# A change to a kernel

A Trainium2 kernel in raw Bass. Each change is traced through the code before it is run; then its result is given, and at the end why.

## The inputs

From the reference program:

~~~python
D_MODEL = 1024
BATCH = 1
SEQ = 256
DEPTH = 1
N_META = 16
BLOCK = 128
PAD_FRONT = BLOCK - N_META
HEAD_DIM = 64
FOX_HEADS = 8
SWA_Q_HEADS = 8
SWA_KV_HEADS = 2
WINDOW = 128
N_BUCKETS = 32
MAX_DISTANCE = 128
D_FF = 2816
EPS = 1e-6
NEG = -1e30
FORGET_BIAS_INIT = 2.0
FOX_W = FOX_HEADS * HEAD_DIM
SWA_QW = SWA_Q_HEADS * HEAD_DIM
SWA_KVW = SWA_KV_HEADS * HEAD_DIM
D_IN = 3 * FOX_W + FOX_HEADS + SWA_QW + 2 * SWA_KVW + 2 * D_MODEL
CHUNK = 64
CONV_CH = D_MODEL // 2
CONV_WIDTH = 31
RET_HEADS = 8
RET_DV = (D_MODEL // 2) // RET_HEADS
RET_DK = RET_DV // 2
D_MIX = CONV_CH + RET_HEADS * RET_DV
N_MEM = 256
XATTN_HEADS = 4
XATTN_HEAD_DIM = D_MODEL // XATTN_HEADS
D_FF_2 = 4 * D_MODEL
ROPE_BASE = 10000.0
IN_SPLITS = (CONV_CH, CONV_CH, RET_HEADS * RET_DK, RET_HEADS * RET_DK, RET_HEADS * RET_DV, RET_HEADS * RET_DV)
D_IN_2 = sum(IN_SPLITS)
_drawn_inputs = setup_inputs
def setup_inputs(seed=0):
    out = dict(first_inputs(seed))
    for name, value in second_inputs(seed + 1).items():
        if name != "x":
            out[name + "_2"] = value
    return out
def setup_inputs(seed=0):
    import zlib
    import numpy as np
    out = dict(_drawn_inputs(seed))
    spreads = {}
    factors = {'forget_bias': 2.85,
     'swa_q_norm': 4.727,
     'swa_k_norm': 5.326,
     'swa_sinks': 8.0,
     'norm_mix_w_2': 3.348,
     'conv_b_2': 3.731,
     'conv_ln_w_2': 6.958,
     'conv_ln_b_2': 7.993,
     'ret_gn_w_2': 8.0,
     'norm_xattn_w_2': 8.0,
     'norm_mem_w_2': 8.0,
     'norm_mlp_w_2': 12.037}
    for name, (base, spread) in spreads.items():
        noise = np.random.default_rng([zlib.crc32(name.encode()), seed]).standard_normal(out[name].shape)
        drawn = base * np.exp(spread * noise) if base else spread * noise
        out[name] = __import__('jax').numpy.asarray(drawn.astype(out[name].dtype))
    for name, factor in factors.items():
        out[name] = (out[name] * factor).astype(out[name].dtype)
    return out
~~~

## The kernel

This version passes the check below. Parts that the changes do not touch are left out, as marked.

~~~python
from contextlib import ExitStack
import numpy as np
import concourse.bass as bass
from concourse import mybir
F32 = mybir.dt.float32
F32R = mybir.dt.float32r
I32 = mybir.dt.int32
ALU = mybir.AluOpType
ACT = mybir.ActivationFunctionType
AX = mybir.AxisListType
P = 128
D = 1024
KT = D // P
HALF = KT // 2
NX = 256
META = 16
T = NX + META
SEG = P + META
# ... lines 19 to 23 left out
HEADS = 8
HD = 64
# ... lines 26 to 28 left out
BUCKETS = 32
CONV = 512
TAPS = 31
XH_DIM = 256
XHEADS = 4
RDK = 32
RING = 4
LEAD = 3
WARM = 13
WIDE = 11
PHASES = [
    ("f1in", 2 * FT, KT, 2 * FT, 4), ("f1out", 2 * KT, WIDE, KT, 2),
    ("mix", 35, KT, 35, 3), ("branch", KT, KT, 2 * KT, 4), ("wo", KT, KT, KT, 4),
# ... lines 42 to 46 left out
V_FOXQ, V_FOXK, V_SWAQ, V_SWAK, V_FBIAS, V_FREQ, V_CONVB, V_LNW, V_LNB, V_GNW, V_SINK = (
# ... lines 48 to 53 left out
def plan():
# ... lines 55 to 59 left out
    need = [max([p + 1 for p in range(g) if banks[p] == b], default=0) for g, b in enumerate(banks)]
    return first, sizes, banks, need
def build(nc, io):
    first, sizes, banks, need = plan()
    C = len(sizes)
    counts = {name: n for name, n, *_ in PHASES}
    plain = range(first["memk"][0], first["memk"][0] + KT)
    def splits(c, like=None):
        at = c if like is None else like
        assert at not in plain
        return c + 1 - (len(plain) if at > plain[0] else 0)
    ctx = ExitStack()
    with ctx:
# ... lines 73 to 75 left out
        def place(name, shape, dt=F32, at=None):
            size = int(np.prod(shape[1:])) * 4
            size = (size + 31) // 32 * 32
            where = top[0] if at is None else at[0]
            t = nc.alloc_sbuf_tensor_at(name, shape, dt, offset=where)
            if at is None:
                top[0] += size
            else:
                at[0] += size
                assert at[0] <= nc.sbuf_usable_end, (name, at[0])
            return t
# ... lines 87 to 93 left out
        ident = place("ident", [P, P])
# ... lines 95 to 113 left out
        at = [area]
        hid2 = place("hid2", [P, 2 * F2T * NX], F32R, at)
        at = [area]
        oy2 = place("oy2", [P, 16, 2, NX], F32R, at)
        qn = place("qn", [P, 8, NX], F32, at)
# ... lines 119 to 125 stand in the diff
        rel = place("rel", [P, HEADS, SEG + T], F32, at)
        att = place("att", [P, 2, SEG + T], F32, at)
# ... lines 128 to 138 stand in the diff
        fexp = place("fexp", [HEADS, T], F32, at)
        fmin = place("fmin", [HEADS, T], F32, at)
        flog = place("flog", [HEADS, T], F32, at)
        fones = place("fones", [HEADS, T], F32, at)
        cum = place("cum", [HEADS, T], F32, at)
# ... lines 144 to 148 left out
        at = [area]
# ... lines 150 to 172 left out
        at = [glu_at]
        qx = place("qx", [P, KT, NX], F32, at)
        at = [v2_at]
        vmem = place("vmem", [P, 2, D], F32, at)
        at = [decay_at]
# ... lines 178 to 180 left out
        at = [area + 2 * F2T * NX * 4]
# ... lines 182 to 185 left out
        at = [area]
        outb = place("outb", [P, KT, NX], F32, at)
        ps = [ctx.enter_context(nc.psum_tensor(f"bank{i}", [P, 512], F32)) for i in range(8)]
# ... lines 189 to 208 left out
        ones_set, mask_set = sem("ones_set"), sem("mask_set")
        angle_step = sem("angle_step")
        ffs = {f: {s: sem(f"{f}_{s}") for s in ("silu", "prod", "hhi", "hlo")} for f in ("f1", "f2")}
# ... lines 212 to 216 left out
        v_tr, v_copied = sem("v_tr"), sem("v_copied")
# ... lines 218 to 221 left out
        at_s, at_bias, at_max, at_neg, at_exp, at_sum, at_inv, at_norm = (
            sem(s) for s in ("at_s", "at_bias", "at_max", "at_neg", "at_exp", "at_sum", "at_inv", "at_norm"))
        at_tr, at_pt, at_pv, o_hi, o_lo = (sem(s) for s in ("at_tr", "at_pt", "at_pv", "o_hi", "o_lo"))
# ... lines 225 to 271 left out
        def split_hi(act, c0, per, i, j):
            static = isinstance(i, int)
            c = c0 + per * i + j
            if static and (c >= C or c in plain):
                return
            s = (c if static else c0 + j) % RING
            tiles = sizes[c] if static else sizes[c0 + per + j]
            act.wait_ge(w_in[s], (c // RING + 1) * 16 if static else (per // RING * i + ((c0 + j) // RING + 1)) * 16)
            if not (static and c < RING):
                act.wait_ge(pe_done, c - (RING - 1))
            nc.scalar.activation(whi[:, s, 0:tiles * P], raw[:, s, 0:tiles * P], ACT.Copy).then_inc(w_hi, 1)
        def split_lo(dve, c0, per, i, j):
            static = isinstance(i, int)
            c = c0 + per * i + j
            if static and (c >= C or c in plain):
                return
            s = (c if static else c0 + j) % RING
            tiles = sizes[c] if static else sizes[c0 + per + j]
            dve.wait_ge(w_hi, splits(c, None if static else c0 + per + j))
            nc.vector.tensor_tensor(wlo[:, s, 0:tiles * P], raw[:, s, 0:tiles * P], whi[:, s, 0:tiles * P],
                                    ALU.subtract).then_inc(w_lo, 1)
# ... lines 293 to 299 left out
        def strip(out, s, tiles, rhs, start=True, stop=True, at=0, before=None, begin=0, end=None):
            for t in range(begin, tiles if end is None else end):
# ... lines 302 to 304 left out
                hi, lo, both = rhs(t)
                first, last = start and t == 0, stop and t == tiles - 1
                if both is None:
                    nc.tensor.matmul(out, whi[:, s, w], hi, start=first, stop=False)
                    nc.tensor.matmul(out, whi[:, s, w], lo, start=False, stop=False)
                    mm = nc.tensor.matmul(out, wlo[:, s, w], hi, start=False, stop=last)
                else:
                    nc.tensor.matmul(out, whi[:, s, w], both, start=first, stop=False)
                    mm = nc.tensor.matmul(out[:, 0:NX], wlo[:, s, w], hi, start=False, stop=last)
            return mm
        def token_sums(out, src, toks, cols, start, stop):
            n = cols.shape[-1]
            for b, tok in enumerate(toks):
                mm = nc.tensor.matmul(out[:, b * n:(b + 1) * n], src[:, tok:tok + P], cols, start=start and b == 0,
                                      stop=stop and b == len(toks) - 1)
            return mm
        def spread(out, values, toks):
            for b, tok in enumerate(toks):
                mm = nc.tensor.transpose(out[:, tok:tok + P], values[:, b:b + 1].to_broadcast([P, P]), ident[:, :])
# ... lines 324 to 402 left out
        def pe_ff_in(pe, name, n, width):
            c0, g0 = first[name]
            rhs = x_rhs("all" if width == T else "packed")
            def body(i, edge):
                for j in range(4):
                    head = edge and i == 0 and j == 0
# ... lines 409 to 419 left out
        def act_ff_in(act, name, n, width):
            c0, g0 = first[name]
            f = ffs[name[:2]]
            def body(i, edge):
                for j in range(4):
# ... lines 425 to 431 left out
                    else:
                        act.wait_ge(f["prod"], u + 1)
                        nc.scalar.activation(hid(0, u, width), hd[:, 0:width], ACT.Copy).then_inc(f["hhi"], 1)
            bodies(act, counts[name], 4, body)
        def dve_ff_in(dve, name, n, width):
            c0, g0 = first[name]
            f = ffs[name[:2]]
            def hidden_lo(u):
                dve.wait_ge(f["hhi"], u + 1)
                nc.vector.tensor_tensor(hid(1, u, width), hd[:, 0:width], hid(0, u, width),
                                        ALU.subtract).then_inc(f["hlo"], 1)
            def body(i, edge):
                for j in range(4):
                    head = edge and i == 0 and j == 0
                    if head:
                        split_lo(dve, c0, 4, i, j + LEAD)
# ... lines 448 to 451 left out
                    if j % 2 == 0:
                        nc.vector.tensor_tensor(tg[:, 0:width], out, rstd[:, 0:width], ALU.mult).then_inc(acc_free, 1)
                        if not head:
# ... lines 455 to 461 left out
                    if not head:
                        split_lo(dve, c0, 4, i, j + LEAD)
            bodies(dve, counts[name], 4, body)
            hidden_lo(FT - 1)
        halves = {"wo": 0, "f2out": KT, "wo2": 2 * KT, "xo": 3 * KT, "down": 4 * KT}
        def pe_residual(pe, name, cpm, width, rhs, ready, late=0):
# ... lines 468 to 475 left out
            def head():
                outs = []
                for j in range(2):
                    pe.wait_ge(w_lo, splits(c0 + j))
                    outs.append(start_group(pe, g0, mpb, 0, j)[:, 0:T if width == T else 2 * NX])
                    one(outs[j], j, end=tiles - late, before=None if j else ready)
                for j in range(2):
                    one(outs[j], j, begin=tiles - late, before=None if j else ready).then_inc(pe_done, 1)
            def body(i, edge):
                opening = edge and i == 0
                if opening and late:
                    head()
# ... lines 488 to 494 left out
            bodies(pe, counts[name], per, body)
        def act_residual(act, name, n, full, cpm, prep=True):
# ... lines 497 to 499 left out
            def body(i, edge):
                for j in range(per):
                    split_hi(act, c0, per, i, j + LEAD)
# ... lines 503 to 506 left out
            bodies(act, counts[name], per, body)
        def dve_residual(dve, name, n, full, cpm, scale, prep=True):
# ... lines 509 to 512 left out
            def body(i, edge):
                for j in range(per):
                    if j % cpm == cpm - 1:
# ... lines 516 to 519 left out
                        if full:
                            nc.vector.scalar_tensor_tensor(res_tile(k, full), flat_or_two(out, full), scale,
                                                           res_tile(k, full), ALU.mult, ALU.add).then_inc(acc_free, 1)
                        else:
                            nc.vector.scalar_tensor_tensor(res_tile(k, full), two(out[:, 0:NX]), scale,
                                                           res_tile(k, full), ALU.mult, ALU.add).then_inc(res_half, 1)
                            dve.wait_ge(res_half, k + (halves[name] + 1))
                            nc.vector.scalar_tensor_tensor(res_tile(k, full), two(out[:, NX:2 * NX]), scale,
                                                           res_tile(k, full), ALU.mult, ALU.add).then_inc(acc_free, 1)
# ... lines 529 to 533 left out
                    split_lo(dve, c0, per, i, j + LEAD)
                    if j % cpm == cpm - 1 and not last:
                        if prep:
                            dve_prep(dve, n, k, full)
                        dve_square(dve, n, k, full, m % 2)
            bodies(dve, counts[name], per, body)
# ... lines 540 to 546 stand in the diff
                return kn[:, t, :], T, V_FOXK
            if t < 8:
                return qn[:, t - 4, :], NX, V_FOXQ
# ... lines 550 to 558 stand in the diff
            wide = q < 5 or q == 9 or V_FIRST <= q < GATES
            rhs = x_rhs("all" if wide else "x")
            strip(out[:, 0:T if wide else NX], (mc + q) % RING, KT, rhs,
                  before=wait_x(pe, N_MIX) if q == 0 else None).then_inc(pe_done, 1)
        def pe_mix(pe):
# ... lines 564 to 580 stand in the diff
            if q == 0:
                pe_stat(pe, N_MIX, True)
            if q == 1:
                pe_norm(pe, N_MIX, True)
            if 4 <= q < 4 + QKT:
                t = q - 4
                pe.wait_ge(qk_r, t + 1)
                if t:
                    pe.wait_ge(qk_n, t)
                for b, tok in enumerate(blocks(qk_tile(t)[1])):
                    mm = nc.tensor.transpose(ps[6][:, tok:tok + P], qk_wide[:, t % 2, b * P:(b + 1) * P], ident[:, :])
                mm.then_inc(qk_bc, 1)
            if 3 <= q < 3 + QKT:
                t = q - 3
                pe.wait_ge(qk_sq, t + 1)
                if t:
                    pe.wait_ge(qk_sd, t)
                token_sums(ps[7], sq[:, t % 2, :], blocks(qk_tile(t)[1]), head_cols, True, True).then_inc(qk_ss, 1)
            if q == 6:
                pe.wait_ge(rel_const, 32)
                pe.wait_ge(table_set, 1)
                pe.wait_ge(norm_r, N_MIX + 1)
                nc.tensor.matmul(ps[4][0:HEADS, 0:REL_X], table[:, :], onehot[:, 0:REL_X], start=True, stop=True)
                nc.tensor.matmul(ps[5][0:HEADS, 0:REL_M], table[:, :], onehot[:, REL_X:], start=True,
                                 stop=True).then_inc(rel_mm, 1)
            if q == 8:
                pe.wait_ge(f_dve, 6)
                pe.wait_ge(rel_row, 2)
                for tt, tok in enumerate((0, SEG)):
                    mm = nc.tensor.matmul(ps[5][:, tt * HEADS:(tt + 1) * HEADS], cum[:, tok:tok + P],
                                          ident[0:HEADS, 0:HEADS], start=True, stop=True)
                mm.then_inc(cq_mm, 1)
            if V_FIRST < q <= GATES:
                t = q - 1 - V_FIRST
                pe.wait_ge(acc_free, mg + q)
# ... lines 616 to 682 stand in the diff
            if q == 1:
                act.wait_ge(acc_free, mg + 1)
                nc.scalar.activation(fabs[:, :], fa[:, :], ACT.Abs,
                                     bias=vecs[0:HEADS, V_FBIAS:V_FBIAS + 1]).then_inc(f_act, 1)
                act.wait_ge(f_act, 1)
                nc.scalar.activation(fexp[:, :], fabs[:, :], ACT.Exp, scale=-1.0).then_inc(f_act, 1)
                act.wait_ge(f_act, 2)
                nc.scalar.activation(flog[:, :], fexp[:, :], ACT.Ln, bias=ones[0:HEADS, 0:1]).then_inc(f_act, 1)
            if 3 <= q < 3 + QKT:
                t = q - 3
                dst, width, _ = qk_tile(t)
                act.wait_ge(acc_free, mg + t + 2)
                if t >= 2:
                    act.wait_ge(qk_ss, t - 1)
                nc.scalar.activation(sq[:, t % 2, 0:width], dst, ACT.Square).then_inc(qk_sq, 1)
            if 4 <= q < 4 + QKT:
                t = q - 4
                n = 2 * len(blocks(qk_tile(t)[1]))
                is_q = qk_tile(t)[2] in (V_FOXQ, V_SWAQ)
                act.wait_ge(qk_ss, t + 1)
                if t >= 2:
                    act.wait_ge(qk_r, t - 1)
                nc.scalar.activation(qk_root[:, t % 2, 0:n], ps[7][:, 0:n], ACT.Sqrt,
                                     bias=epsc[:, 1:2] if is_q else epsc[:, 0:1],
                                     scale=1.0 if is_q else 1.0 / HD).then_inc(qk_sd, 1)
            if q == 7:
                act.wait_ge(rel_mm, 1)
                nc.scalar.activation(relrow[:, 0:REL_X], ps[4][0:HEADS, 0:REL_X], ACT.Copy).then_inc(rel_row, 1)
                nc.scalar.activation(relrow[:, REL_X:], ps[5][0:HEADS, 0:REL_M], ACT.Copy).then_inc(rel_row, 1)
            if V_FIRST + 2 <= q <= GATES + 1:
                t = q - 2 - V_FIRST
# ... lines 714 to 737 stand in the diff
            dve.wait_ge(vec_in, 16)
            for q in range(STEP0):
                if q == 0:
                    split_lo(dve, mc, 1, q, LEAD)
                    dve_norm(dve, N_MIX, True)
                if 4 <= q < 4 + QKT:
# ... lines 744 to 748 left out
                    nc.vector.reciprocal(qk_inv[:, t % 2, 0:n], qk_root[:, t % 2, 0:n]).then_inc(qk_inv_set, 1)
                    dve.wait_ge(qk_inv_set, t + 1)
                    nc.vector.tensor_copy(qk_wide[:, t % 2, 0:n * HD].rearrange("p (n d) -> p n d", d=HD),
                                          qk_inv[:, t % 2, 0:n].unsqueeze(2).to_broadcast([P, n, HD])).then_inc(qk_r, 1)
                if 5 <= q < 5 + QKT:
                    t = q - 5
                    dst, width, col = qk_tile(t)
                    dve.wait_ge(qk_bc, t + 1)
                    nc.vector.scalar_tensor_tensor(dst, dst, vecs[:, col:col + 1], ps[6][:, 0:width], ALU.mult,
                                                   ALU.mult).then_inc(qk_n, 1)
                dve_mix_read(dve, q)
                if q == 0:
                    dve_forget_min(dve)
                if q == 2:
                    dve_forget_scan(dve)
                if q == 9:
                    dve.wait_ge(cq_mm, 1)
# ... lines 766 to 786 stand in the diff
            if q == 0:
                nc.vector.tensor_tensor(fa[:, :], out[0:HEADS, 0:T], rstd[0:HEADS, 0:T], ALU.mult).then_inc(acc_free, 1)
            elif q <= QKT:
                dst, width, _ = qk_tile(q - 1)
                if width == T:
                    nc.vector.tensor_tensor(dst, out[:, 0:T], rstd[:, 0:T], ALU.mult).then_inc(acc_free, 1)
                else:
                    nc.vector.tensor_tensor(two(dst), two(out[:, 0:NX]), seg(rstd[:, :]), ALU.mult).then_inc(acc_free, 1)
            elif q < GATES:
                t = q - V_FIRST
                if t >= 2:
                    dve.wait_ge(v_tr, t - 1)
                nc.vector.tensor_tensor(vt[:, t % 2, :], out[:, 0:T], rstd[:, 0:T], ALU.mult).then_inc(acc_free, 1)
            else:
                if q == GATES:
                    dve.wait_ge(rel_out, 16)
                    dve.wait_ge(ck_out, 16)
                nc.vector.tensor_tensor(two(gate[:, q - GATES, :]), two(out[:, 0:NX]), seg(rstd[:, :]),
                                        ALU.mult).then_inc(acc_free, 1)
        def dve_forget_min(dve):
            dve.wait_ge(acc_free, mg + 1)
            nc.vector.tensor_scalar(fmin[:, :], fa[:, :], vecs[0:HEADS, V_FBIAS:V_FBIAS + 1], 0.0, ALU.add,
                                    ALU.min).then_inc(f_dve, 1)
            nc.vector.memset(fones[:, :], 1.0).then_inc(f_dve, 1)
        def dve_forget_scan(dve):
            dve.wait_ge(f_act, 3)
            dve.wait_ge(f_dve, 2)
            nc.vector.tensor_tensor(fa[:, :], flog[:, :], fmin[:, :], ALU.subtract).then_inc(f_dve, 1)
            dve.wait_ge(f_dve, 3)
            nc.vector.tensor_tensor_scan(cum[:, P:SEG], fones[:, P:SEG], fa[:, P:SEG], 0.0, ALU.mult,
                                         ALU.add).then_inc(f_dve, 1)
            dve.wait_ge(f_dve, 4)
            nc.vector.tensor_tensor_scan(cum[:, 0:P], fones[:, 0:P], fa[:, 0:P], cum[:, SEG - 1:SEG], ALU.mult,
                                         ALU.add).then_inc(f_dve, 1)
            dve.wait_ge(f_dve, 5)
# ... lines 822 to 829 stand in the diff
                    dve.wait_ge(ck_in, 16)
                    dve.wait_ge(mask_set, 4)
                    dve.wait_ge(qk_n, QKT)
                nc.vector.scalar_tensor_tensor(bm[:, 0:SEG], ckb[:, h, 0:SEG], cq[:, h:h + 1], mask[:, 0:SEG],
                                               ALU.add, ALU.add).then_inc(at_bias, 1)
                nc.vector.scalar_tensor_tensor(bm[:, SEG:], ckb[:, h, :], cq[:, HEADS + h:HEADS + h + 1],
                                               mask[:, SEG:], ALU.add, ALU.add).then_inc(at_bias, 1)
                dve.wait_ge(at_bias, 2 * u + 2)
                bias, least = bm[:, :], (-3.0e38, -3.0e38)
            else:
# ... lines 840 to 864 stand in the diff
                pe.wait_ge(w_lo, splits(bc + m))
                for br in range(2):
                    out = start_group(pe, bg, 2, m, br)
                    if m == 0:
                        pe.wait_ge(o_lo, 4 * br + 4)
                    mm = strip(out[:, 0:NX], (bc + m) % RING, 4, rows_rhs(oy2, 4 * br), at=4 * br)
                mm.then_inc(pe_done, 1)
        def act_branch(act):
            for m in range(KT):
                split_hi(act, bc, 1, m, LEAD)
                if m == 0:
                    act.wait_ge(acc_free, mg + counts["mix"])
# ... lines 877 to 879 left out
                nc.scalar.activation(oy2[:, 8 + m, 0, :], hd[:, 0:NX], ACT.Copy).then_inc(y_hi, 1)
        def dve_branch(dve):
            def low(m):
                dve.wait_ge(y_hi, m + 1)
                nc.vector.tensor_tensor(oy2[:, 8 + m, 1, :], hd[:, 0:NX], oy2[:, 8 + m, 0, :], ALU.subtract).then_inc(y_lo, 1)
            for m in range(KT):
# ... lines 886 to 889 left out
                for br, dst in enumerate((tg, tu)):
# ... lines 891 to 895 left out
                nc.vector.tensor_tensor(hd[:, 0:NX], tg[:, 0:NX], tu[:, 0:NX], ALU.add).then_inc(y_step, 1)
                if m == KT - 1:
                    low(m)
                split_lo(dve, bc, 1, m, LEAD)
# ... lines 900 to 902 left out
        STEPS = counts["mixb"] + counts["memk"]
# ... lines 904 to 913 left out
        def pe_mixb(pe):
            for q in range(STEPS):
# ... lines 916 to 921 left out
                if q < 20:
                    rhs = x_rhs("packed")
                    mm = strip(out[:, 0:NX], s, KT, rhs, before=wait_x(pe, N_MIXB) if q == 0 else None)
                else:
                    if q == 20:
                        pe.wait_ge(m_scaled, KT)
                    for t in range(KT):
                        mm = nc.tensor.matmul(out[:, 0:NX], raw[:, s, t * P:(t + 1) * P], mem[:, t, :], start=t == 0,
                                              stop=t == KT - 1)
                mm.then_inc(pe_done, 1)
# ... lines 932 to 949 left out
                if RV < q <= RV + 4:
# ... lines 951 to 955 left out
                    for tt in range(2):
                        mm = nc.tensor.transpose(ps[3][:, NX + tt * P:NX + (tt + 1) * P], src[:, tt * P:(tt + 1) * P],
                                                 ident[:, :])
                    mm.then_inc(rv_tr, 1)
                if q >= RET0:
                    pe_retention(pe, q - RET0)
                if q == LN0 + 1:
                    pe.wait_ge(conv_step, 4 * TAPS)
                    pe.wait_ge(ra_dec, HEADS)
                    for t in range(4):
                        mm = nc.tensor.matmul(ps[4][:, 0:NX], ones[:, :], cy[:, t, :], start=t == 0, stop=t == 3)
                    mm.then_inc(ln_mu, 1)
                if q == LN0 + 2:
                    for t in range(4):
                        pe.wait_ge(ln_sq, t + 1)
                        mm = token_sums(ps[5], csq[:, t, :], blocks(NX), one_col, t == 0, t == 3)
# ... lines 972 to 975 left out
        def pe_retention(pe, r):
# ... lines 977 to 1002 left out
            if r >= 6 and r % 2 == 0 and (r - 6) // 2 < 4:
# ... lines 1004 to 1006 left out
                for b, tok in enumerate(blocks(NX)):
                    for h in range(2):
                        v = col_inv[:, 1, 2 * b + h:2 * b + h + 1].to_broadcast([P, HD])
                        mm = nc.tensor.matmul(ps[7][h * HD:(h + 1) * HD, NX + tok:NX + tok + P], v, ident[:, :],
# ... lines 1011 to 1075 left out
        def act_conv_out(act):
            for t in range(4):
                act.wait_ge(ln_n, t + 1)
                nc.scalar.activation(cy[:, t, :], cy[:, t, :], ACT.Silu,
                                     bias=vecs[:, V_LNB + t:V_LNB + t + 1]).then_inc(ln_z, 1)
# ... lines 1081 to 1268 left out
        def pe_xturn(pe, h):
# ... lines 1270 to 1273 left out
            for t in range(2):
                for qt in range(2):
                    mm = nc.tensor.transpose(ps[6][:, t * NX + qt * P:t * NX + (qt + 1) * P],
                                             p[:, qt * NX + t * P:qt * NX + (t + 1) * P], ident[:, :])
            mm.then_inc(xs_tr, 1)
        def pe_xvalues(pe, h):
# ... lines 1280 to 1283 left out
            for dt in range(2):
                col = h * XH_DIM + dt * P
                for t in range(2):
                    mm = nc.tensor.matmul(ps[7][:, dt * NX:(dt + 1) * NX], vmem[:, t, col:col + P],
# ... lines 1288 to 1307 left out
        def act_xexp(act, h):
            s = xsmall[:, h, :]
            act.wait_ge(xs_neg, h + 1)
            for qt in range(2):
                nc.scalar.activation(xatt[:, h, qt * NX:(qt + 1) * NX], ps[4 + h % 2][:, qt * NX:(qt + 1) * NX],
                                     ACT.Exp, bias=s[:, 2 + qt:3 + qt], scale=XH_DIM ** -0.5,
                                     accum_out=s[:, 4 + qt:5 + qt]).then_inc(xs_exp, 1)
# ... lines 1315 to 1368 left out
        def pe_up(pe):
            rhs = x_rhs("packed")
            def body(i, edge):
                for j in range(4):
                    pe.wait_ge(w_lo, splits(uc + 4 * i + j, uc + j))
                    out = start_group(pe, ug, 4, i, j)
                    head = edge and i == 0 and j == 0
# ... lines 1376 to 1391 left out
        def dve_up(dve):
            def low(u):
                dve.wait_ge(up_hhi, u + 1)
                nc.vector.tensor_tensor(hid(1, u, NX), hd[:, 0:NX], hid(0, u, NX), ALU.subtract).then_inc(up_hlo, 1)
            def body(i, edge):
                for j in range(4):
                    head = edge and i == 0 and j == 0
# ... lines 1399 to 1411 left out
                    if not head:
                        split_lo(dve, uc, 4, i, j + LEAD)
# ... lines 1414 to 1418 left out
        def _(sp):
# ... lines 1420 to 1422 left out
            for name, n, tiles, *_ in PHASES:
# ... lines 1424 to 1451 left out
        def _(pool):
            nc.gpsimd.memset(ones[:, :], 1.0).then_inc(ones_set, 1)
            nc.gpsimd.memset(epsc[:, 0:1], EPS).then_inc(ones_set, 1)
            nc.gpsimd.memset(epsc[:, 1:2], HD * EPS).then_inc(ones_set, 1)
            steps = 0
            for m in range(HALF):
# ... lines 1458 to 1463 left out
                if m:
                    pool.wait_ge(pool_sq, steps)
                    nc.gpsimd.tensor_tensor(sg[:, 0:T], sg[:, 0:T], hd[:, 0:T], ALU.add).then_inc(pool_sq, 1)
# ... lines 1467 to 1481 left out
            for period, bits in ((512 * np.pi, 10), (2 * np.pi, 15)):
                done(nc.gpsimd.tensor_scalar(turns[:, :], angle[:, :], float(1.0 / period), magic, ALU.mult, ALU.add))
                done(nc.gpsimd.tensor_scalar(turns[:, :], turns[:, :], -magic, None, ALU.add))
                rest = float(period)
                for p in range(3):
# ... lines 1487 to 1490 left out
                    done(nc.gpsimd.tensor_tensor(angle[:, :], angle[:, :], part[:, :], ALU.subtract))
            done(nc.gpsimd.tensor_scalar(angle[:, :], angle[:, :], 3.1415925, -3.1415925, ALU.min, ALU.max))
            assert step[0] == ANGLE_STEPS
            pool.wait_ge(pe_done, mc)
            nc.gpsimd.memset(table[:, :], NEG).then_inc(table_set, 1)
            pool.wait_ge(table_set, 1)
            pool.dma_start(table[0:BUCKETS, :], io["rel_table"]).then_inc(rel_const, 16)
            pool.dma_start(onehot[:, :], io["onehot"]).then_inc(rel_const, 16)
            nc.gpsimd.memset(mask[:, :], 0.0).then_inc(mask_set, 1)
            pool.wait_ge(mask_set, 1)
            for n, lo in enumerate((0, 2 * SEG)):
# ... lines 1502 to 1508 stand in the diff
            pool.dma_start(ckb[:, :, :], bass.AP(cum_dram, 0, [[0, P], [T, HEADS], [1, T]])).then_inc(ck_in, 16)
            pool.wait_ge(rel_row, 2)
            pool.dma_start(rel_dram.ap(), relrow[:, :]).then_inc(rel_out, 16)
            pool.wait_ge(rel_out, 16)
            rel_row_size = REL_X + REL_M
# ... lines 1514 to 1516 left out
            for col, n, start in ((0, P, 255), (P, META, REL_X + 255), (SEG, P, 127), (SEG + P, META, REL_X + 127),
                                  (2 * SEG, P, 255)):
                src = bass.AP(rel_wide, start, [[HEADS * rel_row_size - 1, P], [rel_row_size, HEADS], [1, n]])
                pool.dma_start(rel[:, :, col:col + n], src).then_inc(rel_in, 16)
# ... lines 1521 to 1525 left out
        def _(act):
# ... lines 1527 to 1530 left out
            act.dma_start(ident[:, :], io["ident"]).then_inc(ident_in, 16)
# ... lines 1532 to 1535 left out
            nc.scalar.activation(whi[:, 0, 0:HALF * P], raw[:, 0, 0:HALF * P], ACT.Copy).then_inc(head_hi, 1)
            act.wait_ge(gain_in, 16)
            for part in range(4):
# ... lines 1539 to 1541 left out
                if part == 0:
                    act.wait_ge(w_in[0], 16)
                    nc.scalar.activation(whi[:, 0, HALF * P:KT * P], raw[:, 0, HALF * P:KT * P],
                                         ACT.Copy).then_inc(w_hi, 1)
            split_hi(act, 0, 1, 1, 0)
            for m in range(HALF, KT):
                if m == HALF + 3:
                    split_hi(act, 0, 1, 2, 0)
# ... lines 1550 to 1566 left out
        def _(dve):
            dve.wait_ge(head_hi, 1)
            nc.vector.tensor_tensor(wlo[:, 0, 0:HALF * P], raw[:, 0, 0:HALF * P], whi[:, 0, 0:HALF * P],
                                    ALU.subtract).then_inc(head_lo, 1)
            dve.wait_ge(gain_in, 16)
            for m in range(KT):
                dve_prep(dve, N_F1, m, True)
                if m == 1:
                    dve.wait_ge(w_hi, 1)
                    nc.vector.tensor_tensor(wlo[:, 0, HALF * P:KT * P], raw[:, 0, HALF * P:KT * P],
                                            whi[:, 0, HALF * P:KT * P], ALU.subtract).then_inc(w_lo, 1)
            split_lo(dve, 0, 1, 1, 0)
            for k in range(3):
                if k == 2:
                    split_lo(dve, 0, 1, 2, 0)
# ... lines 1582 to 1584 left out
                nc.vector.tensor_tensor(sqsum[:, 0:T], sqsum[:, 0:T], sq[:, (k + 1) % 2, 0:T], ALU.add).then_inc(sq_added, 1)
            dve.wait_ge(pool_sq, 7)
            dve.wait_ge(sq_added, 3)
            nc.vector.tensor_tensor(sqsum[:, 0:T], sqsum[:, 0:T], sg[:, 0:T], ALU.add).then_inc(sq_added, 1)
# ... lines 1589 to 1608 left out
        def _(pe):
# ... lines 1610 to 1632 left out
def shape_constants():
    eye = np.eye(P, dtype=np.float32)
    block = np.kron(np.eye(2), np.ones((HD, HD))).astype(np.float32)
    half = RDK // 2
# ... lines 1637 to 1643 left out
    def bucket(d):
        small = BUCKETS // 2
# ... lines 1646 to 1664 left out
def kernel(**inputs):
# ... lines 1666 to 1694 left out
    x, meta = a["x"][0], a["meta_tokens"]
# ... lines 1696 to 1718 left out
    got = run(nc, [arrays], core_ids=[0]).results[0]["out"]
    return np.ascontiguousarray(got.transpose(2, 1, 0).reshape(1, NX, D))
~~~

## The check

Each version is built for the chip and then run in the instruction-level simulator with its race detector on. The run must end, and the outputs must be finite and agree with the reference within bounds. A version can fail by a data race, a semaphore race, a deadlock, NaN or inf, wrong values, a read of memory that it has not written, or a refusal by the build. The simulator fills memory that was never written with NaN and refuses most reads of bytes that still belong to an earlier tile.

## Change 1, to the kernel above

~~~diff
--- before.py
+++ after.py
@@ -119,7 +119,7 @@
         kn = place("kn", [P, 5, T], F32, at)
         v0 = place("v0", [P, 640], F32, at)
         v1 = place("v1", [P, 640], F32, at)
-        vm = place("vm", [META, 640], F32, at)
+        vm = place("vm", [HD + META, 640], F32, at)
         gate_at = at[0]
         gate = place("gate", [P, 16, NX], F32, at)
         ckb = place("ckb", [P, HEADS, T], F32, at)
@@ -128,11 +128,10 @@
         mask = place("mask", [P, SEG + T], F32, at)
         cq = place("cq", [P, 16], F32, at)
         qk_wide = place("qk_wide", [P, 2, 6 * HD], F32, at)
-        small = place("small", [P, 2, 12], F32, at)
+        small = place("small", [P, 24], F32, at)
         at = [work_at]
         bm = place("bm", [P, SEG + T], F32, at)
-        pts = place("pts", [P, 2, 384], F32, at)
-        ptm = place("ptm", [META, 2, NX], F32, at)
+        pts = place("pts", [P, 2, 512], F32, at)
         at = [gate_at]
         fa = place("fa", [HEADS, T], F32, at)
         fabs = place("fabs", [HEADS, T], F32, at)
@@ -540,7 +539,7 @@
         mc, mg = first["mix"]
         QKT = 13
         V_FIRST, GATES = 14, 19
-        UNITS = 16
+        PAIRS = 8
         STEP0 = 18
         def qk_tile(t):
             if t < 4:
@@ -550,9 +549,10 @@
             if t == 8:
                 return kn[:, 4, :], T, V_SWAK
             return qn[:, t - 5, :], NX, V_SWAQ
-        def unit(u):
-            b = HD * (u % 2)
-            return (u // 2, u // 2, b, u) if u < 8 else (u // 2, 4, b, (u - 8) // 2 + 4 * (u % 2))
+        def head(u):
+            return u if u < 8 else (u - 8) // 2 + 4 * (u % 2)
+        def key_tile(p):
+            return p if p < 4 else 4
         def pe_mix_chunk(pe, q):
             pe.wait_ge(w_lo, splits(mc + q))
             out = start_group(pe, mg, 1, q, 0)
@@ -564,17 +564,17 @@
             for q in range(STEP0):
                 pe_mix_chunk(pe, q)
                 pe_mix_extra(pe, q)
-            for u in range(UNITS + 2):
-                q = STEP0 + u
-                if u < UNITS:
-                    pe_scores(pe, u)
-                if q < counts["mix"]:
-                    pe_mix_chunk(pe, q)
-                if 1 <= u <= UNITS:
-                    pe_turn(pe, u - 1)
-                pe_mix_extra(pe, q)
-                if u >= 2:
-                    pe_values(pe, u - 2)
+            for p in range(PAIRS):
+                pe_scores(pe, p)
+                pe_mix_chunk(pe, STEP0 + 2 * p)
+                pe_mix_extra(pe, STEP0 + 2 * p)
+                if p:
+                    pe_values(pe, p - 1)
+                pe_mix_chunk(pe, STEP0 + 2 * p + 1)
+                pe_mix_extra(pe, STEP0 + 2 * p + 1)
+                pe_turn(pe, p)
+            pe_mix_chunk(pe, STEP0 + 2 * PAIRS)
+            pe_values(pe, PAIRS - 1)
         def v_bank(t):
             return ps[7] if t else ps[3]
         def pe_mix_extra(pe, q):
@@ -616,67 +616,77 @@
                 if t:
                     pe.wait_ge(qk_sd, QKT)
                 if t >= 2:
-                    pe.wait_ge(v_copied, 3 * t)
-                for b, tok in enumerate((0, P, SEG)):
+                    pe.wait_ge(v_copied, 4 * t)
+                for b, tok in enumerate((0, P, SEG, HD)):
                     mm = nc.tensor.transpose(v_bank(t)[:, b * P:(b + 1) * P], vt[:, t % 2, tok:tok + P], ident[:, :])
                 mm.then_inc(v_tr, 1)
-        def pe_scores(pe, u):
-            qt, kt, b, _ = unit(u)
-            if u == 0:
+        def pe_scores(pe, p):
+            kt = key_tile(p)
+            if p == 0:
                 pe.wait_ge(qk_n, QKT)
                 pe.wait_ge(cq_copied, 1)
-            if u >= 2:
-                pe.wait_ge(at_max, 2 * (u - 2) + 2)
-            out = ps[4 + u % 2]
-            nc.tensor.matmul(out[:, 0:SEG], qn[b:b + HD, qt, 0:P], kn[b:b + HD, kt, 0:SEG], start=True, stop=True)
-            nc.tensor.matmul(out[:, SEG:SEG + T], qn[b:b + HD, qt, P:NX], kn[b:b + HD, kt, 0:T],
-                             start=True, stop=True).then_inc(at_s, 1)
-        def pe_turn(pe, u):
-            p = att[:, u % 2, :]
-            pe.wait_ge(at_norm, 2 * u + 2)
-            if u >= 1:
-                pe.wait_ge(at_pt, 2 * u)
-            for n, lo in enumerate((0, SEG, 2 * SEG)):
-                nc.tensor.transpose(ps[6][:, n * P:(n + 1) * P], p[:, lo:lo + P], ident[:, :])
-            for n, lo in enumerate((P, SEG + P)):
-                mm = nc.tensor.transpose(ps[3][:, n * P:(n + 1) * P], p[:, lo:lo + P], ident[:, :])
-            mm.then_inc(at_tr, 1)
-        def pe_values(pe, u):
-            b = HD * (u % 2)
-            h = unit(u)[3]
-            col = h * HD if u < 8 else 512 + (u % 2) * HD
-            pe.wait_ge(at_pt, 2 * u + 2)
-            if u == 0:
-                pe.wait_ge(v_copied, 3 * (GATES - V_FIRST))
-            if u >= 2 and u % 2 == 0:
-                pe.wait_ge(o_lo, u // 2)
-            o = ps[7][b:b + HD, 0:NX]
-            keys, meta = pts[:, u % 2, :], ptm[:, u % 2, :]
-            nc.tensor.matmul(o, v0[:, col:col + HD], keys[:, 0:NX], start=True, stop=False)
-            nc.tensor.matmul(ps[7][b:b + HD, P:NX], v1[:, col:col + HD], keys[:, NX:NX + P], start=False, stop=False)
-            nc.tensor.matmul(o, vm[:, col:col + HD], meta, start=False, stop=True).then_inc(at_pv, 1)
+            else:
+                pe.wait_ge(at_max, 4 * p)
+            for tok, lo, n in ((0, 0, SEG), (P, SEG, T)):
+                for half in range(2):
+                    b = HD * half
+                    mm = nc.tensor.matmul(ps[4 + half][:, lo:lo + n], qn[b:b + HD, p, tok:tok + P],
+                                          kn[b:b + HD, kt, 0:n], start=True, stop=True)
+            mm.then_inc(at_s, 1)
+        turn_banks = (ps[6], ps[3])
+        def pe_turn(pe, p):
+            pe.wait_ge(at_norm, 4 * p + 4)
+            if p:
+                pe.wait_ge(at_pt, 2 * p)
+            for half, bank in enumerate(turn_banks):
+                for n, lo in enumerate((0, SEG, 2 * SEG)):
+                    nc.tensor.transpose(bank[:, n * P:(n + 1) * P], att[:, half, lo:lo + P], ident[:, :])
+                lo = P + half * SEG
+                nc.tensor.transpose(bank[:, 3 * P:4 * P], att[:, :, lo:lo + HD], ident[:, :]).then_inc(at_tr, 1)
+        def pe_values(pe, p):
+            col = p * P if p < 4 else 512
+            pe.wait_ge(at_pt, 2 * p + 2)
+            if p == 0:
+                pe.wait_ge(v_copied, 4 * (GATES - V_FIRST))
+            else:
+                pe.wait_ge(o_lo, p)
+            halves = [(b, slice(col + b, col + b + HD)) for b in (0, HD)]
+            for half, (b, own) in enumerate(halves):
+                nc.tensor.matmul(ps[7][b:b + HD, 0:NX], v0[:, own], pts[:, half, 0:NX], start=True, stop=False)
+            for half, (b, own) in enumerate(halves):
+                nc.tensor.matmul(ps[7][b:b + HD, P:NX], v1[:, own], pts[:, half, NX:NX + P], start=False, stop=False)
+            for b, own in halves:
+                mm = nc.tensor.matmul(ps[7][b:b + HD, 0:NX], vm[b:b + META, own], pts[b:b + META, :, 3 * P:4 * P],
+                                      start=False, stop=True)
+            mm.then_inc(at_pv, 1)
         def act_mix(act):
             act.wait_ge(angle_step, ANGLE_STEPS)
             act.wait_ge(vec_in, 16)
             for q in range(STEP0):
                 split_hi(act, mc, 1, q, LEAD)
                 act_mix_extra(act, q)
-            for u in range(UNITS + 2):
-                q = STEP0 + u
-                if q < counts["mix"]:
+            for p in range(PAIRS):
+                if p:
+                    act_turned(act, p - 1)
+                for q in (STEP0 + 2 * p, STEP0 + 2 * p + 1):
                     split_hi(act, mc, 1, q, LEAD)
-                if u < UNITS:
-                    act_softmax(act, u)
-                act_mix_extra(act, q)
-                if 1 <= u <= UNITS:
-                    v = u - 1
-                    act.wait_ge(at_tr, v + 1)
-                    if v >= 2:
-                        act.wait_ge(at_pv, v - 1)
-                    nc.scalar.activation(pts[:, v % 2, :], ps[6][:, 0:384], ACT.Copy).then_inc(at_pt, 1)
-                    nc.scalar.activation(ptm[:, v % 2, :], ps[3][0:META, 0:NX], ACT.Copy).then_inc(at_pt, 1)
-                if u >= 2 and u % 2 == 1:
-                    act_heads_out(act, (u - 2) // 2)
+                    act_mix_extra(act, q)
+                    if q == STEP0 + 2 * p:
+                        act_softmax(act, 2 * p)
+                        act_softmax(act, 2 * p + 1)
+                        if p:
+                            act_heads_out(act, p - 1)
+                if p == 0:
+                    act_mix_extra(act, STEP0 + 2)
+            act_turned(act, PAIRS - 1)
+            split_hi(act, mc, 1, STEP0 + 2 * PAIRS, LEAD)
+            act_heads_out(act, PAIRS - 1)
+        def act_turned(act, p):
+            for half, bank in enumerate(turn_banks):
+                act.wait_ge(at_tr, 2 * p + half + 1)
+                if p:
+                    act.wait_ge(at_pv, p)
+                nc.scalar.activation(pts[:, half, :], bank[:, :], ACT.Copy).then_inc(at_pt, 1)
         def act_mix_extra(act, q):
             if q == 0:
                 act_norm(act, N_MIX, True)
@@ -714,24 +724,29 @@
                 col = slice(t * P, (t + 1) * P)
                 act.wait_ge(v_tr, t + 1)
                 nc.scalar.activation(v0[:, col], v_bank(t)[:, 0:P], ACT.Copy).then_inc(v_copied, 1)
-                nc.scalar.activation(vm[:, col], v_bank(t)[0:META, P:2 * P], ACT.Copy).then_inc(v_copied, 1)
+                for b, at_col in ((0, P), (HD, 3 * P)):
+                    nc.scalar.activation(vm[b:b + META, t * P + b:t * P + b + HD],
+                                         v_bank(t)[b:b + META, at_col + b:at_col + b + HD], ACT.Copy).then_inc(v_copied, 1)
                 nc.scalar.activation(v1[:, col], v_bank(t)[:, 2 * P:3 * P], ACT.Copy).then_inc(v_copied, 1)
         def act_softmax(act, u):
-            s = small[:, u % 2, :]
-            a = att[:, u % 2, :]
+            half = u % 2
+            a = att[:, half, :]
+            neg, total = small[:, 4 + 2 * half:6 + 2 * half], small[:, 8 + 2 * half:10 + 2 * half]
             act.wait_ge(at_neg, u + 1)
             if u >= 2:
-                act.wait_ge(at_inv, u - 1)
-            nc.scalar.activation(a[:, 0:SEG], a[:, 0:SEG], ACT.Exp, bias=s[:, 2:3], accum_out=s[:, 4:5]).then_inc(at_exp, 1)
+                act.wait_ge(at_inv, u // 2)
+            nc.scalar.activation(a[:, 0:SEG], a[:, 0:SEG], ACT.Exp, bias=neg[:, 0:1],
+                                 accum_out=total[:, 0:1]).then_inc(at_exp, 1)
             if u >= 8:
-                h = unit(u)[3]
-                nc.scalar.activation(s[:, 8:10], s[:, 2:4], ACT.Exp,
+                h = head(u)
+                nc.scalar.activation(small[:, 12 + 2 * half:14 + 2 * half], neg, ACT.Exp,
                                      bias=vecs[:, V_SINK + h:V_SINK + h + 1]).then_inc(at_exp, 1)
-            nc.scalar.activation(a[:, SEG:], a[:, SEG:], ACT.Exp, bias=s[:, 3:4], accum_out=s[:, 5:6]).then_inc(at_exp, 1)
+            nc.scalar.activation(a[:, SEG:], a[:, SEG:], ACT.Exp, bias=neg[:, 1:2],
+                                 accum_out=total[:, 1:2]).then_inc(at_exp, 1)
         def exps(u):
             return 2 * (u + 1) + max(u - 7, 0)
         def act_heads_out(act, t):
-            act.wait_ge(at_pv, 2 * t + 2)
+            act.wait_ge(at_pv, t + 1)
             nc.scalar.activation(oy2[:, t, 0, :], ps[7][:, 0:NX], ACT.Copy).then_inc(o_hi, 1)
         def dve_mix(dve):
             dve.wait_ge(angle_step, ANGLE_STEPS)
@@ -766,21 +781,21 @@
                     nc.vector.tensor_scalar(cq[:, :], ps[5][:, 0:16], -1.0, None, ALU.mult).then_inc(cq_copied, 1)
                 if q:
                     split_lo(dve, mc, 1, q, LEAD)
-            for u in range(UNITS + 2):
-                q = STEP0 + u
-                if u < UNITS:
-                    dve_scores(dve, u)
-                if q < counts["mix"]:
+            for p in range(PAIRS):
+                dve_scores(dve, 2 * p)
+                dve_scores(dve, 2 * p + 1)
+                dve_probs(dve, p)
+                if p:
+                    dve_heads_low(dve, p - 1)
+                for q in (STEP0 + 2 * p, STEP0 + 2 * p + 1):
+                    dve_mix_read(dve, q)
                     split_lo(dve, mc, 1, q, LEAD)
-                if u < UNITS:
-                    dve_probs(dve, u)
-                if q < counts["mix"]:
-                    dve_mix_read(dve, q)
-                if u >= 2 and u % 2 == 1:
-                    t = (u - 2) // 2
-                    dve.wait_ge(o_hi, t + 1)
-                    nc.vector.tensor_tensor(oy2[:, t, 1, :], ps[7][:, 0:NX], oy2[:, t, 0, :],
-                                            ALU.subtract).then_inc(o_lo, 1)
+            dve_mix_read(dve, STEP0 + 2 * PAIRS)
+            split_lo(dve, mc, 1, STEP0 + 2 * PAIRS, LEAD)
+            dve_heads_low(dve, PAIRS - 1)
+        def dve_heads_low(dve, t):
+            dve.wait_ge(o_hi, t + 1)
+            nc.vector.tensor_tensor(oy2[:, t, 1, :], ps[7][:, 0:NX], oy2[:, t, 0, :], ALU.subtract).then_inc(o_lo, 1)
         def dve_mix_read(dve, q):
             out = ps[banks[mg + q]]
             dve.wait_ge(pe_done, mc + q + 1)
@@ -822,8 +837,9 @@
             nc.vector.tensor_tensor_scan(cum[:, SEG:T], fones[:, SEG:T], fa[:, SEG:T], cum[:, P - 1:P], ALU.mult,
                                          ALU.add).then_inc(f_dve, 1)
         def dve_scores(dve, u):
-            h = unit(u)[3]
-            s, a, out = small[:, u % 2, :], att[:, u % 2, :], ps[4 + u % 2]
+            h, half = head(u), u % 2
+            a, out = att[:, half, :], ps[4 + half]
+            top_two, neg = small[:, 2 * half:2 * half + 2], small[:, 4 + 2 * half:6 + 2 * half]
             if u < 8:
                 if u == 0:
                     dve.wait_ge(cq_copied, 1)
@@ -840,25 +856,28 @@
                 if u == 8:
                     dve.wait_ge(rel_in, 80)
                 bias, least = rel[:, h, :], (vecs[:, V_SINK + h:V_SINK + h + 1],) * 2
-            dve.wait_ge(at_s, u + 1)
+            dve.wait_ge(at_s, u // 2 + 1)
             if u >= 2:
-                dve.wait_ge(at_tr, u - 1)
+                dve.wait_ge(at_tr, u // 2 * 2)
             nc.vector.tensor_tensor_reduce(a[:, 0:SEG], out[:, 0:SEG], bias[:, 0:SEG], 1.0, least[0], ALU.add,
-                                           ALU.max, s[:, 0:1]).then_inc(at_max, 1)
+                                           ALU.max, top_two[:, 0:1]).then_inc(at_max, 1)
             nc.vector.tensor_tensor_reduce(a[:, SEG:], out[:, SEG:SEG + T], bias[:, SEG:], 1.0, least[1], ALU.add,
-                                           ALU.max, s[:, 1:2]).then_inc(at_max, 1)
+                                           ALU.max, top_two[:, 1:2]).then_inc(at_max, 1)
             dve.wait_ge(at_max, 2 * u + 2)
-            nc.vector.tensor_scalar(s[:, 2:4], s[:, 0:2], -1.0, None, ALU.mult).then_inc(at_neg, 1)
-        def dve_probs(dve, u):
-            s, a = small[:, u % 2, :], att[:, u % 2, :]
-            dve.wait_ge(at_exp, exps(u))
-            if u >= 8:
-                nc.vector.tensor_tensor(s[:, 4:6], s[:, 4:6], s[:, 8:10], ALU.add).then_inc(at_sum, 1)
-                dve.wait_ge(at_sum, u - 7)
-            nc.vector.reciprocal(s[:, 6:8], s[:, 4:6]).then_inc(at_inv, 1)
-            dve.wait_ge(at_inv, u + 1)
-            nc.vector.tensor_scalar(a[:, 0:SEG], a[:, 0:SEG], s[:, 6:7], None, ALU.mult).then_inc(at_norm, 1)
-            nc.vector.tensor_scalar(a[:, SEG:], a[:, SEG:], s[:, 7:8], None, ALU.mult).then_inc(at_norm, 1)
+            nc.vector.tensor_scalar(neg, top_two, -1.0, None, ALU.mult).then_inc(at_neg, 1)
+        def dve_probs(dve, p):
+            total, inverse = small[:, 8:12], small[:, 16:20]
+            dve.wait_ge(at_exp, exps(2 * p + 1))
+            if p >= 4:
+                nc.vector.tensor_tensor(total, total, small[:, 12:16], ALU.add).then_inc(at_sum, 1)
+                dve.wait_ge(at_sum, p - 3)
+            nc.vector.reciprocal(inverse, total).then_inc(at_inv, 1)
+            dve.wait_ge(at_inv, p + 1)
+            for half in range(2):
+                for n, (lo, hi) in enumerate(((0, SEG), (SEG, SEG + T))):
+                    nc.vector.tensor_scalar(att[:, half, lo:hi], att[:, half, lo:hi],
+                                            small[:, 16 + 2 * half + n:17 + 2 * half + n], None,
+                                            ALU.mult).then_inc(at_norm, 1)
         bc, bg = first["branch"]
         def pe_branch(pe):
             for m in range(KT):
@@ -1502,7 +1521,7 @@
                 nc.gpsimd.affine_select(out=mask[:, lo:lo + P], in_=mask[:, lo:lo + P], compare_op=ALU.is_ge, fill=NEG,
                                         base=0, pattern=[[-1, P]], channel_multiplier=1).then_inc(mask_set, 1)
                 pool.wait_ge(mask_set, n + 2)
-            nc.gpsimd.memset(small[:, :, :], 0.0).then_inc(mask_set, 1)
+            nc.gpsimd.memset(small[:, :], 0.0).then_inc(mask_set, 1)
             pool.wait_ge(f_dve, 6)
             pool.dma_start(cum_dram.ap(), cum[:, :]).then_inc(ck_out, 16)
             pool.wait_ge(ck_out, 16)
~~~

### Trace

1. Hunks in order.
 - `vm` goes from META to HD+META partitions. `small` becomes [P, 24]. `pts` becomes [P, 2, 512], and `ptm` is removed.
 - UNITS and `unit` give way to PAIRS = 8, `head` and `key_tile`.
 - `pe_mix` is reordered by pairs. V transposes gain a fourth block in `ps[3]`/`ps[7]`, and `v_copied` rises by 4 per tile.
 - `pe_scores`, `pe_turn` and `pe_values` work per pair on banks 4, 5, 6, 3 and 7, with `at_s`, `at_max`, `at_norm`, `at_tr`, `at_pt`, `at_pv` and `o_lo`.
 - `act_mix` is reordered, with new `act_turned` and one extra `act_mix_extra` call. V copies split `vm` in two.
 - `act_softmax`, `dve_scores` and `dve_probs` use new `small` columns. `dve_mix` is reordered. The Pool memset follows the new `small` shape.

2. Space. `small` was 2*12*4 = 96 bytes and is 24*4 = 96. `pts` plus `ptm` was 3072+2048 bytes; `pts` is now 4096. The row of `vm` stays 640*4 bytes. No region grows.

3. Do the meta rows land right? The transpose at token P puts tokens 128..143 on partitions 0..15. The one at token HD = 64 puts those tokens on partitions 64..79, in bank columns 384..511. The copy for b = 64 reads `v_bank(t)[64:80, 448:512]` into `vm[64:80, t*128+64:t*128+128]`. `pe_values` reads `vm[b:b+META, own]` with `own` starting at col+b, exactly those columns. The unwritten quarters of `vm` are never read. Closed.

4. Do the turned probabilities match? Banks 6 and 3 take half 0 and half 1 at lo = 0, 144, 288. Columns 384..511 take `att[:, :, lo:lo+HD]`, lo = 128 for bank 6 and 272 for bank 3, ending at 192 and 336, inside 416. Partitions 0..15 are half 0's meta keys and 64..79 are half 1's, bank 6 for query block 0 and bank 3 for block 1. `pts[b:b+META, :, 3*P:4*P]` gives 16 rows by 2*128 queries. The values match, and all 512 columns of each bank are written before `bank[:, :]` is copied. The stationary operand has two free dimensions; the Trainium skill describes later dimensions as element steps in a partition, so hardware form is satisfied. The builder's own shape check is not printed.

5. Bank rules on PE. In `pe_scores` the halves use row tiles 0 and 64 but banks 4 and 5. In `pe_values` half 0 writes partitions 0..63 of `ps[7]` and half 1 writes 64..127. The Trainium skill's PSUM page limits a `first_mm` clear to the quadrants written, so half 1's start leaves half 0's bits set. The two meta matmuls come from row tiles 0 and 64 into different quadrants of one bank. That page quotes AWS against different row tiles in one bank at once, while its measured collision is in one bank and quadrant. This is a lesser risk, left open.

6. Pair semaphores. For p = 1: scores waits `at_max` 4 (two per unit); turn waits `at_norm` 8 and `at_pt` 2; `act_turned(1)` waits `at_tr` 3 then 4 and `at_pv` 1; values waits `at_pt` 4 and `o_lo` 1. For p = 7: 28, 32, 14, 15/16 and 7, 16 and 7. DVE at u = 14 waits `at_s` 8 and `at_tr` 14. `exps(9)` = 20+2 = 22, with two sink exponentials by then. `small` columns are top 0:4, neg 4:8, total 8:12, sink 12:16, inverse 16:20, disjoint. `at_inv` >= u//2 protects total. Counts agree.

7. Is there a deadlock at the start? PE runs scores(0), chunk 18, extra(18), chunk 19, extra(19), turn(0). extra(19) needs `acc_free` mg+19, supplied by `dve_mix_read(18)` after `dve_probs(0)`, and `v_copied` 16, supplied by ACT's extra(19), which needs only `v_tr` 4 from PE extra(18). ACT's softmaxes precede it and need `at_neg` from scores(0). At the end, `split_hi` at q = 33 waits for chunk 32 and at q = 34 for chunk 33, both before anything of PE that depends on them. No cycle appears.

8. Which q values does `act_mix_extra` receive? For p = 0 the inner loop calls q = 18 and 19, then `if p == 0: act_mix_extra(act, STEP0 + 2)` calls q = 20. For p = 1 the loop is `for q in (STEP0 + 2 * p, STEP0 + 2 * p + 1)`, that is 20 and 21, and calls `act_mix_extra(act, q)` with q = 20 again. Is that second call empty? The guard is `V_FIRST + 2 <= q <= GATES + 1`, 16 to 20, so q = 20 gives t = 4 both times. The body waits `v_tr` >= 5, already met, and copies four blocks out of `v_bank(4)` = `ps[7]` again. `v_copied` goes to 20 after the first call and to 24 after the second.

9. What orders the repeated reads of `ps[7]` against `pe_values(0)`, its next writer? PE waits `at_pt` >= 2 and `v_copied` >= 4*5 = 20. ACT's sequence is extra(20) first call (`v_copied` 20), `act_turned(0)` (`at_pt` 2), `split_hi` at q = 20, extra(20) second call. Both PE waits are therefore met before the second call starts. Earlier PE waits do not help: scores(1) waits `at_max` 4 from DVE, and chunk 20 waits for weight splits issued at q = 17. In the other direction, the second call waits only for `v_tr` 5, and the `split_hi` before it for `pe_done` mc+20, meaning chunk 19. Neither implies values(0) is finished or not begun.

10. Could timing hide it? `split_hi` at q = 20 handles chunk 23, whose ring slot is that of chunk 19, so its load can delay ACT while PE passes chunk 20 and starts values(0). In either order no semaphore connects PE's write of `ps[7][b:b+HD, 0:NX]` with ACT's read of `v_bank(4)[:, 0:P]`. If ACT is later, `v0[:, 512:640]` takes partial head sums and the grouped heads become wrong too. The PSUM page also makes a TensorE write beside a ScalarE read in one bank and quadrant a collision.

11. Remaining places. The repeated writes to `v0`, `vm` and `v1` columns 512..639 do not meet values(0), which reads columns 0..127; values(4) waits `at_pt` 10 from later ACT work. `ps[3]` is free at turn(0), since extra(16) waited `v_copied` 8. `ps[6]` is free by `qk_n` 13 in scores(0). `oy2` low parts follow `o_hi` t+1, and branch waits on `o_lo` 4 and 8 still match one increment per pair.

12. Weighing. The doubled `act_mix_extra(act, 20)` leaves an unordered ACT read and PE write of bank 7 on every schedule, as printed. Wrong values would be its consequence. Builder objection to the two-dimensional stationary operand, and the row tiles sharing a bank, are only possible. The forecast is a data race on `ps[7]` between the second V copy of t = 4 and `pe_values(0)`.

Verdict before the run: it fails with a data race (chance of passing: 7 in 100).

### Result

The version was refused by the build.

~~~text
AssertionError: matmul: the stationary operand (lhsT) lowers to [[832, 128], [416, 2], [1, 64]], which must be a [K, M] pattern with exactly one free dimension (got 3 dims including the partition dim); slice or rearrange lhsT so its free dims merge (the compiler back end: "RHS AP can only have one free dimension")
  line 1627, in build: @block.tensor
  line 1636, in _: pe_mix(pe)
  line 575, in pe_mix: pe_turn(pe, p)
  line 645, in pe_turn: nc.tensor.transpose(bank[:, 3 * P:4 * P], att[:, :, lo:lo + HD], ident[:, :]).then_inc(at_tr, 1)
~~~

## Trying a fix

The message refuses `att[:, :, lo:lo + HD]` as the stationary operand of the `transpose` in `pe_turn`. A row of `att` is 2 * (144 + 272) = 832 elements, and the step between halves is 416, so [416, 2], [1, 64] cannot merge into one free dimension. The change's packed transpose sets this off. A repair needs one 64-column operand per half, written to partitions 0..63 and 64..127, with `at_tr` raised once per bank. A `matmul` against `ident` does so; `pe_retention` already writes 64-partition halves that way.

Steps 8 and 9 also hold: ACT copies `ps[7]` again at q = 20, unordered with `pe_values(0)`. Removing the early call cures it, since `v_copied` 20 then follows the only copy.

~~~diff
--- before.py
+++ after.py
@@ -643,5 +643,8 @@
                     nc.tensor.transpose(bank[:, n * P:(n + 1) * P], att[:, half, lo:lo + P], ident[:, :])
                 lo = P + half * SEG
-                nc.tensor.transpose(bank[:, 3 * P:4 * P], att[:, :, lo:lo + HD], ident[:, :]).then_inc(at_tr, 1)
+                for h in range(2):
+                    mm = nc.tensor.matmul(bank[h * HD:(h + 1) * HD, 3 * P:4 * P], att[:, h, lo:lo + HD], ident[:, :],
+                                          start=True, stop=True)
+                mm.then_inc(at_tr, 1)
         def pe_values(pe, p):
             col = p * P if p < 4 else 512
@@ -677,6 +680,4 @@
                         if p:
                             act_heads_out(act, p - 1)
-                if p == 0:
-                    act_mix_extra(act, STEP0 + 2)
             act_turned(act, PAIRS - 1)
             split_hi(act, mc, 1, STEP0 + 2 * PAIRS, LEAD)
~~~

Each new operand has one free dimension, and the two products fill all 128 partitions of columns 384..511 before the bank's single `at_tr` increment. `v_copied` now stops at 20, and ACT reaches q = 20 after `pe_done` for chunk 19 and `v_tr` 5, both ahead of `pe_values(0)`, so no cycle forms. What remains is the moving operand `pts[b:b + META, :, 3 * P:4 * P]` with two free dimensions, and the interleaved groups in `ps[7]`. Passing is likelier than not. Chance of passing: 77 in 100.

The patched version passed the check.

The run confirms that the build accepts the split products and that results agree; it was not run on a chip. The two-dimensional moving operand and interleaved `ps[7]` groups passed too. The patch cures the fault for the check. The refused version never executed, so the race and its edit are not separately proven. In each bank one packed transpose becomes two matmuls, and the early t = 4 copy goes. One operand per half is not the only repair: copying both slices into one contiguous [P, 128] tile first would also give one free dimension. The lines of `start_group` and of the weight loads are left out, so the claim that no cycle forms rests on this run.

## Why change 1 failed

TensorE computes `in.T @ identity` for a transpose (the Trainium skill, PE-mode transpose), so the data is the stationary operand. The builder, by its own message, wants that operand to have exactly one free dimension. Before the change, `pe_turn` took `p[:, lo:lo + P]` from one half of `att`, a single contiguous run.

On a chip. The build refuses this version, so no program exists and nothing reaches a chip.

The trace in hindsight. Step 4 reached the line but accepted its form, leaving only the builder's unprinted check open: "The stationary operand has two free dimensions ... so hardware form is satisfied." It took the general operand encoding as enough for `lhsT`, which has its own limit. Step 12 then ranked this as "only possible", below the race, although a build refusal precedes any run.

The race of steps 8 to 10 follows from the printed code. It is a second fault and not the one reported, so the forecast in step 12 is false.

Step 11 has a slip: the wait for `v_copied` 8 stands in `pe_mix_extra` at q = 17 (t = 2), not 16; `ps[3]` is still free by then. The patched version keeps the two row tiles in bank 7 that step 5 left open.

To carry over. When a transpose or matmul takes a new slice as its stationary operand, write out the lowered [step, count] list and check that the free dimensions merge into one. A slice across an outer dimension, with an inner step of 1 and more than one element wide, that is narrower than the outer step does not merge.
